# A change to a kernel

A Trainium2 kernel in raw Bass. Each change is traced through the code before it is run; then its result is given, and at the end why.

## The inputs

From the reference program:

~~~python
D_MODEL = 1024
BATCH = 1
SEQ = 1024
DEPTH = 1
DEC_BATCH = 8
DEC_SEQ = 4
PAST_LEN = 8192
PAGE_SIZE = 128
GROUP_DIM = 64
W_A = 6 * GROUP_DIM
W_B = 4 * GROUP_DIM
W_C = 6 * GROUP_DIM
D_MIX = W_A + W_B + W_C
D_IN = 2 * W_A + W_B + 3 * W_C
CONV_A_WIDTH = 31
CONV_A_HIST = CONV_A_WIDTH - 1
POOL_WINDOWS = (2, 4, 8, 16)
POOL_GROUP = W_B // len(POOL_WINDOWS)
POOL_HIST = max(POOL_WINDOWS) - 1
CONV_C_WIDTH = 3
CONV_C_HIST = CONV_C_WIDTH - 1
N_EXPERT_GROUPS = 4
EXPERTS_PER_GROUP = 4
N_EXPERTS = N_EXPERT_GROUPS * EXPERTS_PER_GROUP
TOP_K = 2
D_EXPERT = 512
LN_EPS = 1e-5
DEEPNORM_ALPHA = (2 * DEPTH) ** 0.25
DEEPNORM_BETA = (8 * DEPTH) ** -0.25
kernel_name = 'hybrid_conv_pool_shortconv_hiermoe_step'
_drawn_inputs = setup_inputs
def setup_inputs(seed: int = 0) -> dict:
    key = jax.random.key(seed)
    ks = jax.random.split(key, 32)
    f = jnp.float32
    nrm = lambda k, shape, s: jax.random.normal(k, shape, f) * s
    L = DEPTH
    return {
        'x_prompt': nrm(ks[0], (BATCH, SEQ, D_MODEL), 1.0),
        'x_sample': nrm(ks[1], (DEC_BATCH, DEC_SEQ, D_MODEL), 1.0),
        'state_conv_a': nrm(ks[2], (L, DEC_BATCH, CONV_A_HIST, W_A), 0.5),
        'state_pool_b': nrm(ks[3], (L, DEC_BATCH, POOL_HIST, W_B), 1.0),
        'state_conv_c': nrm(ks[4], (L, DEC_BATCH, CONV_C_HIST, W_C), 0.5),
        'w_in': nrm(ks[5], (L, D_MODEL, D_IN), D_MODEL ** -0.5),
        'b_in': nrm(ks[6], (L, D_IN), 0.02),
        'conv_a_w': nrm(ks[7], (L, CONV_A_WIDTH, W_A), CONV_A_WIDTH ** -0.5),
        'conv_a_b': nrm(ks[8], (L, W_A), 0.02),
        'ln_a_g': 1.0 + nrm(ks[9], (L, W_A), 0.02),
        'ln_a_b': nrm(ks[10], (L, W_A), 0.02),
        'w_pool': nrm(ks[11], (L, len(POOL_WINDOWS), POOL_GROUP, POOL_GROUP), POOL_GROUP ** -0.5),
        'pool_scale': 1.0 + nrm(ks[12], (L, W_B), 0.1),
        'conv_c_w': nrm(ks[13], (L, CONV_C_WIDTH, W_C), CONV_C_WIDTH ** -0.5),
        'w_out': nrm(ks[14], (L, D_MIX, D_MODEL), DEEPNORM_BETA * D_MIX ** -0.5),
        'b_out': nrm(ks[15], (L, D_MODEL), 0.02),
        'ln1_g': 1.0 + nrm(ks[16], (L, D_MODEL), 0.02),
        'ln1_b': nrm(ks[17], (L, D_MODEL), 0.02),
        'w_router_group': nrm(ks[18], (L, D_MODEL, N_EXPERT_GROUPS), D_MODEL ** -0.5),
        'b_router_group': nrm(ks[19], (L, N_EXPERT_GROUPS), 0.01),
        'w_router_expert': nrm(ks[20], (L, D_MODEL, N_EXPERTS), D_MODEL ** -0.5),
        'b_router_expert': nrm(ks[21], (L, N_EXPERTS), 0.01),
        'w_gate': nrm(ks[22], (L, N_EXPERTS, D_MODEL, D_EXPERT), D_MODEL ** -0.5),
        'w_up': nrm(ks[23], (L, N_EXPERTS, D_MODEL, D_EXPERT), D_MODEL ** -0.5),
        'w_down': nrm(ks[24], (L, N_EXPERTS, D_EXPERT, D_MODEL), DEEPNORM_BETA * D_EXPERT ** -0.5),
        'ln2_g': 1.0 + nrm(ks[25], (L, D_MODEL), 0.02),
        'ln2_b': nrm(ks[26], (L, D_MODEL), 0.02),
    }
def setup_inputs(seed=0):
    import zlib
    import numpy as np
    out = dict(_drawn_inputs(seed))
    spreads = {}
    factors = {'conv_a_b': 4.577,
     'ln_a_g': 20.035,
     'ln_a_b': 41.254,
     'b_out': 11.719,
     'b_router_group': 22.072,
     'b_router_expert': 20.41,
     'ln2_g': 21.992,
     'ln2_b': 21.958,
     'pool_scale': 3.786,
     'state_conv_c': 2.714}
    for name, (base, spread) in spreads.items():
        noise = np.random.default_rng([zlib.crc32(name.encode()), seed]).standard_normal(out[name].shape)
        drawn = base * np.exp(spread * noise) if base else spread * noise
        out[name] = __import__('jax').numpy.asarray(drawn.astype(out[name].dtype))
    for name, factor in factors.items():
        out[name] = (out[name] * factor).astype(out[name].dtype)
    return out
~~~

## The kernel

This version passes the check below. Parts that the changes do not touch are left out, as marked.

~~~python
from contextlib import ExitStack
import concourse.bass as bass
from concourse import mybir
F32 = mybir.dt.float32
F32R = mybir.dt.float32r
BF16 = mybir.dt.bfloat16
I32 = mybir.dt.int32
U32 = mybir.dt.uint32
ALU = mybir.AluOpType
ACT = mybir.ActivationFunctionType
AX = mybir.AxisListType.X
ds = bass.ds
P = 128
D = 1024
SEQ, DECB, DECT = 1024, 8, 4
NS = DECB * DECT
TOK = SEQ + NS
KD = D // P
NT = (TOK + P - 1) // P
GRP = TOK // 3
LASTP = SEQ - 2 * GRP
# ... lines 22 to 28 left out
NG, EPG = 4, 4
NE = NG * EPG
# ... lines 31 to 34 left out
MAXT = (2 * TOK + NE * (P - 1)) // P
NTAB = MAXT + 3
# ... lines 37 to 39 left out
LA, LAS = HA + SEQ, HA + DECT
EXTA = CA * (LA + DECB * LAS)
LB, LBS = HB + SEQ, HB + DECT
LC, LCS = HC + SEQ, HC + DECT
# ... lines 44 to 55 left out
def build(nc, x_prompt, x_sample, st_a, st_b, st_c, w_in, b_in, conv_a_w, conv_a_b, ln_a_g, ln_a_b,
# ... lines 57 to 59 left out
    acc_dram = nc.dram_tensor("sum_rows", (TOK + P, D), F32).ap()
    first_dram = nc.dram_tensor("first_store", (P, 1), F32).ap()
    xp, xs = x_prompt[0], x_sample.rearrange("b t d -> (b t) d")
    yp, ys = y_p[0], y_s.rearrange("b t d -> (b t) d")
    with ExitStack() as ctx:
# ... lines 65 to 67 left out
        def S(name):
            if name not in sems:
                sems[name] = ctx.enter_context(nc.semaphore(name))
            return sems[name]
# ... lines 72 to 79 left out
        NTI = sb("NTI", [P, 2 * NE], I32)
# ... lines 81 to 90 left out
        wrt = const(KD * (NG + NE))
        brt = const(NG + NE)
        winv, wmin, tpos, rcnt = const(CB), const(CB), const(HB + 1), const(CB * (HB + 1))
        epsc, zc = const(1), const(1)
        def pcol(block):
            return pcB[:, block:block + 1] if isinstance(block, int) else pcB[:, ds(block, 1)]
# ... lines 97 to 123 left out
        def mx(n):
            a = moff[0]
            moff[0] += n
            assert moff[0] <= KD * TOK
            return MIX[:, a:a + n]
# ... lines 129 to 137 left out
        rstd = [wpool[:, 195 + 18 * q:196 + 18 * q] for q in range(2)]
        nmr = [wpool[:, 196 + 18 * q:197 + 18 * q] for q in range(2)]
        ig = mx(P)
        it = mx(NTAB)
        tokid = mx(NT + 1)
        dsc = mx(EPG)
        iint = mx(P).bitcast(I32)
        g9 = [mx(NT) for _ in range(10)]
        g36 = [mx(NT * NG).rearrange("p (i c) -> p i c", i=NT) for _ in range(8)]
        OHB = mx(2 * NT * NE).rearrange("p (k i e) -> p k i e", k=2, i=NT)
        OH1, OH2 = (OHB[:, k].rearrange("p i (g j) -> p i g j", g=NG) for k in range(2))
        prod = mx(NT * NE).rearrange("p (i g j) -> p i g j", i=NT, g=NG)
        Mb = mx(NT * NE // 2).bitcast(BF16).rearrange("p (i e) -> p i e", i=NT)
        ntf, inc, exc, ci, ci2 = (mx(NE) for _ in range(5))
        r18 = [mx(2 * NT).rearrange("p (k i) -> p k i", k=2) for _ in range(6)]
        wgt = mx(2 * NT).rearrange("p (k i) -> p k i", k=2)
        wpart = [mx(2 * NT).bitcast(BF16).rearrange("p (h k i) -> p h k i", h=2, k=2) for _ in range(2)]
        wrem = [mx(2 * NT).rearrange("p (k i) -> p k i", k=2) for _ in range(2)]
        ohp = RAW[:, OFF_BC:OFF_BC + NT * P].bitcast(BF16).rearrange("p (k i m) -> p k i m", k=2, i=NT)
        oht = RAW[:, OFF_BC + NT * P:OFF_BC + NT * (P + 2 * NTAB)].bitcast(BF16
                  ).rearrange("p (k i h m) -> p k i h m", k=2, i=NT, h=2)
        ohe = RAW[:, OFF_BC + NT * (P + 2 * NTAB):OFF_BC + NT * (P + 4 * NTAB)
                  ].rearrange("p (k i m) -> p k i m", k=2, i=NT)
        tabf = mx(2 * NTAB)
        table = mx(NTAB).bitcast(U32)
        idxc = mx(1).bitcast(U32)
        otw = mx(3 * NT * NTAB).bitcast(BF16).rearrange("p (k i h m) -> p k i h m", k=2, i=NT, h=3)
# ... lines 165 to 174 stand in the diff
        out_a = RAW[:, OFF_STAGE:OFF_STAGE + 3 * WA].rearrange("p (s n) -> p s n", s=3)
        out_b = F2[:, 0:3 * WB].rearrange("p (s n) -> p s n", s=3)
        out_ap, out_c = (F2[:, TOK + i * WA:TOK + (i + 1) * WA] for i in range(2))
        out_cp = RAW[:, OFF_STAGE + 3 * WA:OFF_STAGE + 4 * WA]
        stdev = [F2[:, 2 * TOK + g * GRP:2 * TOK + (g + 1) * GRP] for g in range(3)]
        wsum_p = [mix[:, 5 + i] for i in range(2)]
        wsum_s = [RAW[:, OFF_STAGE + i * DECB * LBS:OFF_STAGE + (i + 1) * DECB * LBS]
                  .rearrange("p (b t) -> p b t", b=DECB) for i in range(2)]
        prods = [(mix[:, 5 + c], F2[:, TOK:2 * TOK], mix[:, 6 + c] if c < CC - 1 else gs) for c in range(CC)]
        PER_A, PER_B = P // LAS, P // LBS
        squares = F2[:, 3 * TOK:4 * TOK].rearrange("p (c t) -> p c t", c=CA)
        sample_prod = mix[:, 7, 0:DECT * DECB * TAPS].rearrange("p (t b j) -> p t b j", t=DECT, b=DECB)
        vec_rows = MIX[:, 0:2 * P].rearrange("p (s n) -> p s n", s=2)
        hist_a = MIX[:, 2 * P:2 * P + 2 * WA].rearrange("p (s n) -> p s n", s=2)
        hist_b = MIX[:, 2 * P + 2 * WA:2 * P + 2 * WA + WB]
        hist_c = MIX[:, 2 * P + 2 * WA + WB:2 * P + 3 * WA + WB]
        jobs = ([(f"m{g}", "centred", 3 * (g + 1)) for g in range(3)]
                + [("a0", "state_out_a", 1), ("a1", "state_out_a", 2), ("v0", "stdev_a", 1),
                   ("a2", "state_out_a", 3), ("a3", "state_out_a", 4), ("v1", "stdev_a", 2),
                   ("c0", "state_out_bc", 1), ("c1", "state_out_bc", 2), ("v2", "stdev_a", 3),
                   ("p00", "pool_out", 1), ("p10", "pool_out", 2), ("b01", "state_out_bc", 4), ("b2", "state_out_bc", 5)]
                + [(f"p{c}{g}", "pool_out", CB * g + c + 1) for g in range(1, 3) for c in range(CB)])
        job_no = {name: j for j, (name, _, _) in enumerate(jobs)}
        MB = {name: 6 + j % 2 for j, (name, _, _) in enumerate(jobs)}
        def misc_ready(eng, name):
            eng.wait_ge(S("misc_done"), job_no[name] + 1)
        def conv_steps(eng, c):
# ... lines 202 to 204 left out
                eng.wait_ge(S("sample_conv"), 2 * c)
            for t in range(DECT):
                eng.tensor_tensor(sample_prod[:, t], aS[:, c, :, t:t + TAPS], w_all, ALU.mult
                                  ).then_inc(S("sample_taps"), 1)
            sem, base = S("conv_taps"), 2 * TAPS * c
            accs = (bank(6), bank(7))
            outs = (mix[:, c, 0:512], mix[:, c, 512:SEQ])
            for j in range(TAPS):
                w = pcA[:, j * CA + c:j * CA + c + 1]
                ins_ = (aP[:, c, j:j + 512], aP[:, c, j + 512:j + SEQ])
                for h in range(2):
                    if j == 0:
                        if c > 0:
                            eng.wait_ge(sem, base - 1 + h)
                        ins = eng.tensor_scalar(accs[h], ins_[h], w, pcol(COL_CB + c), ALU.mult, ALU.add)
                    else:
                        eng.wait_ge(sem, base + 2 * (j - 1) + h + 1)
                        ins = eng.scalar_tensor_tensor(accs[h] if j < TAPS - 1 else outs[h], ins_[h], w, accs[h],
                                                       ALU.mult, ALU.add)
                    ins.then_inc(sem, 1)
                    if j == 1 and h == 1:
                        tail = mix[:, c, SEQ:]
                        eng.wait_ge(S("sample_taps"), DECT * (c + 1))
                        eng.tensor_reduce(tail.rearrange("p (b t) -> p t b", b=DECB), sample_prod, AX, ALU.add
                                          ).then_inc(S("sample_conv"), 1)
                    if j == 2 and h == 1:
                        eng.wait_ge(S("sample_conv"), 2 * c + 1)
# ... lines 232 to 239 stand in the diff
            return (xg if NORMS[k] == NT else x1c[NORMS[k]])[0:norm_rows(k)]
        def normed(k):
            b = 2 if k % 2 == 0 else 0
            return PS[0:norm_rows(k), b:b + 2, :].rearrange("p b n -> p (b n)")
        def x_bank(i):
            return 2 + 2 * (i % 3)
        def group_of(i):
            return (i * P + rows_of(i) - 1) // GRP
        N_U, N_C, N_BG = 2 * CA, 2 * CA + CB, 2 * CA + CB + 2 * CC
        def wait_lo(eng, e, u):
            eng.wait_ge(S("unit_lo"), 6 * e + u + 1)
        def lo_unit(eng, e, u):
            _h, l = unit_parts(u)
            eng.wait_ge(S("unit_hi"), 6 * e + u + 1)
            eng.tensor_tensor(by_row(u, l), raw_rows(u), by_row(u, unit_parts(u)[0].bitcast(F32)), ALU.subtract
                              ).then_inc(S("unit_lo"), 1)
        def unit_parts(u):
            if u < 4:
                return wo[:, 0, 2 * u:2 * u + 2, :], wo[:, 1, 2 * u:2 * u + 2, :]
            return wd[:, 0, 2 * (u - 4):2 * (u - 3), :], wd[:, 1, 2 * (u - 4):2 * (u - 3), :]
        def unit_raw(u):
            return unit[u].rearrange("p (k n) -> p k n", k=2)
        def raw_rows(u):
            if u < 4:
                return unit[u].rearrange("p (s k f) -> p k s f", s=2, k=2)
            return unit_raw(u)
        def by_row(u, part):
            return part.rearrange("p k (s f) -> p k s f", s=2) if u < 4 else part
        def first_last(eng, e):
            return [eng.value_load(NTI[0:1, ds(e + h * NE, 1)], min_val=0, max_val=MAXT - 1) for h in range(2)]
        def expert_tiles(eng, tile):
            eng.wait_ge(S("counts_ready"), 2)
            def one(e, splits):
                first, last = first_last(eng, e)
                with eng.If(first < last):
                    with eng.Fori(first, last) as t:
                        tile(t, e, False)
                tile(last, e, splits)
            with eng.Fori(0, NE - 1) as e:
                one(e, True)
            one(NE - 1, None)
        def load_unit(sp, e, u):
            if u < 4:
                for h, w in enumerate((w_gate, w_up)):
                    src = w[0, ds(e, 1)].rearrange("a (p k) f -> p (a k) f", p=P)[:, 2 * u:2 * u + 2, :]
                    sp.dma_start(unit[u][:, h * D:(h + 1) * D].rearrange("p (k f) -> p k f", k=2), src
                                 ).then_inc(S(f"unit_raw{u}"), 16)
            else:
                v = u - 4
                src = w_down[0, ds(e, 1), v * 2 * P:(v + 1) * 2 * P, :].rearrange("a (p k) n -> p (a k) n", k=2)
# ... lines 290 to 301 left out
        def _(sp):
# ... lines 303 to 305 left out
            def load_w(n, q, block_):
                src = w_in[0, :, ds(block_ * P, P)].rearrange("(k p) m -> p k m", p=P)
# ... lines 308 to 380 left out
            for i in range(NT):
                sp.wait_ge(S("x1_ready"), i + 1)
                M = rows_of(i)
                sp.dma_start(x1_dram[i * P:i * P + M, :], trow[(i + 2) % 3][0:M]).then_inc(S("x1_stored"), 16)
                sp.dma_start(acc_dram[i * P:i * P + M, :], trow[(i + 2) % 3][0:M]).then_inc(S("sum_stored"), 16)
                if i == 0:
                    sp.dma_start(x1_dram[TOK:TOK + P, :], trow[2]).then_inc(S("pad_stored"), 16)
                    sp.dma_start(acc_dram[TOK:TOK + P, :], trow[2]).then_inc(S("pad_stored"), 16)
                    sp.wait_ge(S("pad_stored"), 32)
                if i + 3 < NT:
                    sp.wait_ge(S("x1_stored"), 16 * (i + 1))
                    sp.wait_ge(S("sum_stored"), 16 * (i + 1))
                    sp.wait_ge(S("x1_turned"), i + 1)
                    load_t(i + 3)
                if i == 0:
                    for u in range(4):
                        sp.wait_ge(S("wo_lo"), u + 1)
                        load_unit(sp, 0, u)
            sp.wait_ge(S("mix_lo"), NT)
            for u in (4, 5):
                load_unit(sp, 0, u)
            def load_expert(e):
                for u in range(6):
                    wait_lo(sp, e - 1, u)
                    load_unit(sp, e, u)
            load_expert(1)
            with sp.Fori(2, NE) as e:
                load_expert(e)
            for u in range(6):
                wait_lo(sp, NE - 1, u)
# ... lines 411 to 426 stand in the diff
            def then(ins):
                pool.wait_ge(own.sem, own(ins))
            own(pool.memset(ident, 0.0))
            own(pool.memset(ones, 1.0))
            own(pool.memset(TRI[:, :, :], 1.0))
            own(pool.memset(wpool, 0.0))
            own(pool.memset(epsc, EPS))
            for a, hist in ((aP, HA), (bP, HB), (cP, HC)):
                own(pool.memset(a[:, :, 0:hist], 0.0))
            own(pool.iota(tpos, [[1, HB + 1]], base=1, channel_multiplier=0, allow_small_or_imprecise_dtypes=True))
            pool.wait_ge(own.sem, own.n)
            pool.affine_select(out=ident, in_=ident, compare_op=ALU.not_equal, fill=1.0, base=0,
                               pattern=[[-1, P]], channel_multiplier=1).then_inc(S("ident_ready"), 1)
            pool.affine_select(out=TRI[:, 0, :], in_=TRI[:, 0, :], compare_op=ALU.is_gt, fill=0.0, base=0,
                               pattern=[[1, P]], channel_multiplier=-1).then_inc(S("ident_ready"), 1)
            def win_lo(n, q):
                pool.wait_ge(S("win_hi"), n + 1)
                pool.tensor_tensor(win[:, q, 1], wraw[q].rearrange("p (k m) -> p k m", k=KD),
                                   win[:, q, 0].bitcast(F32), ALU.subtract).then_inc(S("win_lo"), 1)
            def gate_mul(m, n, P_, S_, c, hist):
                pool.wait_ge(S("projected"), n)
                pool.wait_ge(S("history_in"), 4)
                p_, s_ = P_[:, ds(c, 1), hist:hist + SEQ], S_[:, ds(c, 1), :, hist:hist + DECT]
                pool.tensor_tensor(p_, p_, gs[:, 0:SEQ].rearrange("p (a t) -> p a t", a=1), ALU.mult
                                   ).then_inc(S("gate_mul"), 1)
                pool.tensor_tensor(s_, s_, gs[:, SEQ:].rearrange("p (a b t) -> p a b t", a=1, b=DECB), ALU.mult
                                   ).then_inc(S("gate_mul"), 1)
# ... lines 454 to 461 left out
            pool.dma_start(wrt.rearrange("p (k c) -> p k c", k=KD)[:, :, NG:NG + NE],
                           w_re[0].rearrange("(k p) c -> p k c", p=P)).then_inc(S("router_in"), 16)
            pool.dma_start(brt[:, 0:NG], b_rg[0:1, :].to_broadcast((P, NG))).then_inc(S("router_in"), 16)
            pool.dma_start(brt[:, NG:], b_re[0:1, :].to_broadcast((P, NE))).then_inc(S("router_in"), 16)
# ... lines 466 to 471 left out
            def window_sum(c, i):
# ... lines 473 to 477 left out
                sums(pool.tensor_tensor(t[i % 2][:, lo:LB], a[:, lo:LB], a[:, lo - step:LB - step], ALU.add))
                sums(pool.tensor_tensor(u[i % 2][:, :, lo:LBS], b[:, :, lo:LBS], b[:, :, lo - step:LBS - step],
                                        ALU.add))
            def minus_token(c):
                pool.wait_ge(sums.sem, sums.n)
                m = mix[:, CA + c]
                for h in range(2):
# ... lines 485 to 487 left out
                    pool.tensor_tensor(m[r, 0:HB + 1], t[h][r, HB:2 * HB + 1], rc[r, c], ALU.mult
# ... lines 489 to 491 left out
                pool.tensor_tensor(m[:, 0:SEQ], m[:, 0:SEQ], bP[:, c, HB:], ALU.subtract).then_inc(S("pooled"), 1)
                ms = m[:, SEQ:].rearrange("p (b t) -> p b t", b=DECB)
                pool.tensor_tensor(ms, ms, bS[:, c, :, HB:], ALU.subtract).then_inc(S("pooled"), 1)
            def short_conv(c):
                o, p1, p2 = prods[c]
                pool.wait_ge(S("tap_products"), c + 1)
                pool.tensor_tensor(o, o, p1, ALU.add).then_inc(S("short_conv"), 1)
                pool.wait_ge(S("short_conv"), 2 * c + 1)
                pool.tensor_tensor(o, o, p2, ALU.add).then_inc(S("short_conv"), 1)
# ... lines 501 to 527 left out
            pool.wait_ge(S("mix_lo"), NT)
            for dst, n, base, step, mult in ((ig, P, 0, 1, 0), (it, NTAB, 0, 1, 0), (tokid[:, 0:NT], NT, -TOK, P, 0),
                                             (tokid[:, NT:], 1, 0, 0, 1), (dsc, EPG, EPG, -1, 0),
                                             (padc, 1, TOK, 0, 1)):
                own2(pool.iota(dst, [[step, n]], base=base, channel_multiplier=mult,
                               allow_small_or_imprecise_dtypes=True))
            pool.memset(epso, EPS / ALPHA ** 2).then_inc(S("tail_eps"), 1)
            pool.memset(carrier[:, 1:2], 0.0).then_inc(S("y_copied"), 1)
            pool.wait_ge(S("y_copied"), 1)
            pool.wait_ge(S("pad_stored"), 32)
            pool.wait_ge(S("sum_stored"), 16 * NT)
            pool.dma_start(first_dram, carrier[:, 1:2]).then_inc(S("y_stored"), 16)
            def index(t):
                pool.tensor_copy(idxc, table[:, ds(t, 1)]).then_inc(S("index_copied"), 1)
            def gather(t):
                pool.wait_ge(S("index_copied"), t + 1)
                pool.tensor_tensor(carrier[:, 0:1], epsc, epsc, ALU.add)
                pool.indirect_dma_start(xg, None, x1_dram, bass.IndirectOffsetOnAxis(ap=idxc, axis=0),
                                        bounds_check=TOK - 1, oob_is_err=False
                                        ).then_inc(S("rows_in"), 16)
            pool.wait_ge(S("table_ready"), 1)
            index(0)
            pool.wait_ge(S("x1_stored"), 16 * NT)
            gather(0)
            pool.wait_ge(S("rows_in"), 16)
            index(1)
            pool.wait_ge(S("xe_turned"), 1)
# ... lines 555 to 560 stand in the diff
                pool.wait_ge(S("scatter_index"), t + 1)
                pool.tensor_tensor(carrier[:, 2:3], epsc, epsc, ALU.add).then_inc(S("sums_ready"), 1)
                pool.wait_ge(S("rows_in"), 16 * t + 32)
                pool.tensor_tensor(carrier[:, 3:4], epsc, epsc, ALU.add)
# ... lines 565 to 571 stand in the diff
                    return
                pool.wait_ge(S("xe_turned"), t + 2)
                gather(t + 2)
                pool.wait_ge(S("y_stored"), 16 * t + 16)
                pool.tensor_copy(scat, table[:, ds(t, 1)]).then_inc(S("scatter_index"), 1)
                pool.wait_ge(S("scatter_index"), t + 1)
                pool.wait_ge(S("y_copied"), t + 2)
                pool.tensor_tensor(carrier[:, 3:4], epsc, epsc, ALU.add)
                pool.indirect_dma_start(acc_dram, bass.IndirectOffsetOnAxis(ap=scat, axis=0), yrow, None,
                                        compute_op=ALU.add).then_inc(S("y_stored"), 16)
# ... lines 582 to 601 stand in the diff
                act.wait_ge(S(f"win_raw{q}"), 16 * ((n - q) // 2 + 1) if isinstance(n, int) else (n - q) * 8 + 16)
                act.activation(win[:, q, 0], wraw[q].rearrange("p (k m) -> p k m", k=KD), ACT.Copy
                               ).then_inc(S("win_hi"), 1)
            win_hi(0, 0)
            def x_hi(i, M):
                act.wait_ge(S("x_turned"), i + 1)
                for h in range(2):
                    act.activation(xT[:, 0, 4 * h:4 * h + 4, ds(i * P, M)],
                                   bank(x_bank(i) + h).rearrange("p (k m) -> p k m", k=4)[:, :, 0:M], ACT.Copy
                                   ).then_inc(S("x_hi"), 1)
            for i in range(NT):
                x_hi(i, rows_of(i))
            win_hi(1, 1)
            def evacuate(n, q, col_, func, dst_p, dst_s):
                act.wait_ge(S("multiplied"), n + 1)
                b = pcol(col_)
                for g in range(2):
                    act.activation(dst_p(g * GRP, GRP), bank(3 * q + g, GRP), func, bias=b)
                act.activation(dst_p(2 * GRP, LASTP), bank(3 * q + 2, LASTP), func, bias=b)
                act.activation(dst_s, bank(3 * q + 2, GRP)[:, LASTP:].rearrange("p (b t) -> p b t", b=DECB),
                               func, bias=b).then_inc(S("projected"), 1)
            def to_ext(n, q, col_, P_, S_, c, hist, func=ACT.Identity):
                evacuate(n, q, col_, func,
                         lambda a, m: P_[:, ds(c, 1), hist + a:hist + a + m].rearrange("p a t -> p (a t)"),
                         S_[:, ds(c, 1), :, hist:hist + DECT].rearrange("p a b t -> p (a b) t"))
            def to_gs(n, q, col_, func):
                evacuate(n, q, col_, func, lambda a, m: gs[:, a:a + m],
                         gs[:, SEQ:].rearrange("p (b t) -> p b t", b=DECB))
# ... lines 630 to 643 left out
            def window_scale(c):
                act.wait_ge(S("window_sums"), 4 if c == 0 else 12)
                m = mix[:, CA + c]
                for h in range(2):
                    r = slice(64 * h, 64 * h + 64)
                    w = winv[r, c:c + 1]
                    act.activation(m[r, HB + 1:SEQ], wsum_p[h][r, 2 * HB + 1:LB], ACT.Copy, scale=w)
                    mm = act.activation(m[r, SEQ:].rearrange("p (b t) -> p b t", b=DECB), wsum_s[h][r, :, HB:],
                                        ACT.Copy, scale=w)
                mm.then_inc(S("window_scaled"), 1)
            def tap_products(c):
# ... lines 655 to 657 left out
                for j in range(3):
                    w = pcol(COL_CW + j * CC + c)
                    act.activation(prods[c][j][:, 0:SEQ], cP[:, c, j:j + SEQ], ACT.Copy, scale=w)
                    mm = act.activation(prods[c][j][:, SEQ:].rearrange("p (b t) -> p b t", b=DECB),
# ... lines 662 to 702 left out
            def deviation(g):
                misc_ready(act, f"v{g}")
                act.activation(stdev[g], bank(MB[f"v{g}"], GRP), ACT.Sqrt, bias=epsc, scale=1.0 / WA
# ... lines 706 to 765 left out
            for i in range(NT):
# ... lines 767 to 774 left out
                act.activation(sd[i % 2][0:M], mv[i % 2][0:M, 1:2], ACT.Sqrt, bias=epsc[0:M]).then_inc(S("stdev1"), 1)
# ... lines 776 to 782 left out
                    turn_copy(i - 1)
            for u in (1, 2):
                hi_unit(0, u)
            turn_copy(NT - 1)
            hi_unit(0, 3)
            act.wait_ge(S("logits_less"), 1)
            act.activation(g36[4], g36[3], ACT.Exp).then_inc(S("exps"), 1)
            act.wait_ge(S("logits_less"), 2)
            act.activation(g9[5], g9[4], ACT.Exp).then_inc(S("exps"), 1)
            for u in (4, 5):
                hi_unit(0, u)
            def xe_hi(t):
                act.wait_ge(S("xe_turned"), t + 1)
                act.activation(xe[:, 0], PS[:, 2:4, :].rearrange("p b (k m) -> p (b k) m", k=4), ACT.Copy
                               ).then_inc(S("xe_hi"), 1)
            for h, sem in enumerate(("half_turned", "xe_turned")):
                act.wait_ge(S(sem), 1)
                act.activation(xe[:, 0, 4 * h:4 * h + 4], bank(2 + h).rearrange("p (k m) -> p k m", k=4), ACT.Copy
                               ).then_inc(S("half_hi" if h == 0 else "xe_hi"), 1)
            def y_copy(t):
                act.wait_ge(S("unit_used"), 6 * t + 6)
                act.wait_ge(S("y_stored"), 16 * t + 16)
                act.wait_ge(S("gates_ready"), 1)
                act.activation(yrow, PS[:, 5:7, :].rearrange("p b n -> p (b n)"), ACT.Copy,
                               scale=gates[:, ds(t, 1)]).then_inc(S("y_copied"), 1)
            def norms_last(t):
                act.wait_ge(S("hidden"), 2 * t + 2)
# ... lines 810 to 816 stand in the diff
                    act.wait_ge(S("norm2"), 2 * (k + 1))
                    if k >= 2:
                        act.wait_ge(S("out_scaled"), k - 1)
                    act.activation(normed(k), r, ACT.Identity, bias=nmr[q][0:M], scale=rstd[q][0:M]
                                   ).then_inc(S("out_normed"), 1)
            def tile(t, e, last):
                act.wait_ge(S("first_half"), t + 1)
                act.activation(hid[:, 0:256], bank(0)[:, 0:256], ACT.Silu).then_inc(S("silu_done"), 1)
                if last:
                    for u in (0, 1):
                        act.wait_ge(S("unit_used"), 6 * t + u + 1)
                        hi_unit(e + 1, u)
                act.wait_ge(S("hid_turned"), 2 * t + 1)
                act.activation(he[:, 0, 0:2, :], bank(4)[:, 0:256].rearrange("p (k m) -> p k m", k=2), ACT.Copy
                               ).then_inc(S("he_hi"), 1)
                act.wait_ge(S("unit_used"), 6 * t + 4)
                act.activation(hid[:, 256:512], bank(1)[:, 0:256], ACT.Silu).then_inc(S("silu_done"), 1)
                if last is not None:
                    xe_hi(t + 1)
                act.wait_ge(S("hid_turned"), 2 * t + 2)
                act.activation(he[:, 0, 2:4, :], bank(4)[:, 256:512].rearrange("p (k m) -> p k m", k=2), ACT.Copy
                               ).then_inc(S("he_hi"), 1)
                if last:
                    for u in (2, 3):
                        hi_unit(e + 1, u)
                if last is None:
                    norms_last(t)
                    return
                y_copy(t)
                if last:
# ... lines 847 to 851 left out
        def _(dve):
# ... lines 853 to 864 left out
            def x_lo(i, M):
                for h in range(2):
                    dve.wait_ge(S("x_hi"), 2 * i + h + 1)
                    dve.tensor_tensor(xT[:, 1, 4 * h:4 * h + 4, ds(i * P, M)],
                                      bank(x_bank(i) + h).rearrange("p (k m) -> p k m", k=4)[:, :, 0:M],
                                      xT[:, 0, 4 * h:4 * h + 4, ds(i * P, M)].bitcast(F32), ALU.subtract
# ... lines 871 to 887 left out
            for g in range(3):
                misc_ready(dve, f"m{g}")
                for c in range(CA):
                    m = mix[:, c, g * GRP:(g + 1) * GRP]
                    dve.scalar_tensor_tensor(m, bank(MB[f"m{g}"], GRP), -1.0 / WA, m, ALU.mult, ALU.add
                                             ).then_inc(S("centred"), 1)
            def norm_a(g):
# ... lines 895 to 897 left out
                for c in range(CA):
                    m = mix[:, c, g * GRP:(g + 1) * GRP]
                    dve.tensor_tensor(m, m, stdev[g], ALU.mult).then_inc(S("ln_a_norm"), 1)
            def short_mul(c, groups=range(3)):
                dve.wait_ge(S("short_conv"), 2 * (c + 1))
                for g in groups:
# ... lines 904 to 908 left out
                    dve.scalar_tensor_tensor(m, bank(3 * (c % 2) + g, GRP), pcol(BLK_BG + c), m, ALU.add, ALU.mult
# ... lines 910 to 931 left out
            def scales(i, sem):
# ... lines 933 to 936 left out
                dve.scalar_tensor_tensor(nmr[q][0:M], mv[q][0:M, 0:1], -1.0, rstd[q][0:M], ALU.mult, ALU.mult
                                         ).then_inc(S("norm" + sem), 1)
            def logits(i):
                M = rows_of(i)
                dve.wait_ge(S("routed"), i + 1)
                dve.tensor_tensor(L[0:M, i, :], bank(6, NG + NE, M), brt[0:M], ALU.add).then_inc(S("logits"), 1)
            for i in range(NT):
# ... lines 944 to 946 left out
                dve.scalar_tensor_tensor(r, r, ALPHA, bc_bo[0:M], ALU.mult, ALU.add).then_inc(S("residual"), 1)
                dve.wait_ge(S("residual"), i + 1)
                dve.wait_ge(S("out_multiplied"), i + 1)
                for h in range(2):
                    dve.tensor_tensor(r[:, h * 512:(h + 1) * 512], bank(out_bank(i, h), rows=M),
                                      r[:, h * 512:(h + 1) * 512], ALU.add).then_inc(S("out_taken"), 1)
# ... lines 953 to 960 left out
                dve.tensor_tensor(r, r, bc_g1[0:M], ALU.mult).then_inc(S("x1_scaled"), 1)
                dve.wait_ge(S("x1_scaled"), i + 1)
                dve.tensor_tensor(r, r, bc_b1[0:M], ALU.add).then_inc(S("x1_ready"), 1)
# ... lines 964 to 967 left out
            def do(ins):
                dve.wait_ge(step.sem, step(ins))
# ... lines 970 to 977 left out
            def first_max(v, top, eq, ohv, m):
                do(dve.tensor_reduce(top, v, AX, ALU.max))
                do(dve.tensor_tensor(eq, v, over(top, NG), ALU.is_equal))
                do(dve.tensor_tensor(eq, eq, last4(dsc), ALU.mult))
# ... lines 982 to 987 left out
            do(dve.tensor_tensor(prod, E.rearrange("p i (g j) -> p i g j", g=NG),
                                 ohg.rearrange("p i (g o) -> p i g o", o=1).to_broadcast((P, NT, NG, EPG)), ALU.mult))
            do(dve.tensor_reduce(esel, prod.rearrange("p i g j -> p i j g"), AX, ALU.add))
            first_max(esel, v1, eq, oh1, m9)
            do(dve.scalar_tensor_tensor(esel2, oh1, -3.0e38, esel, ALU.mult, ALU.add))
            first_max(esel2, v2, eq, oh2, m9)
            dve.tensor_tensor(dv, v2, v1, ALU.subtract).then_inc(S("logits_less"), 1)
            for OH, oh in ((OH1, oh1), (OH2, oh2)):
                do(dve.tensor_tensor(OH, ohg.rearrange("p i (g o) -> p i g o", o=1).to_broadcast((P, NT, NG, EPG)),
                                     oh.rearrange("p i (o j) -> p i o j", o=1).to_broadcast((P, NT, NG, EPG)), ALU.mult))
            flat = [o.rearrange("p i g j -> p i (g j)") for o in (OH1, OH2)]
            do(dve.tensor_tensor(Mb, flat[0], flat[1], ALU.add))
            for lo in range(NS, P, 32):
                dve.memset(Mb[lo:lo + 32, NT - 1, :], 0.0).then_inc(S("choices"), 1)
            dve.wait_ge(S("ranked"), 1)
            counts_ps = bank(7)[:, NT * NE:(NT + 1) * NE]
            ciI, ci2I = ci.bitcast(I32), ci2.bitcast(I32)
            do(dve.tensor_scalar(ciI, counts_ps, float(P - 1), None, ALU.add))
            do(dve.tensor_scalar(ci2I, ciI, 7, None, ALU.logical_shift_right))
            do(dve.tensor_scalar(ntf, ci2I, 1.0, None, ALU.max))
            do(dve.tensor_tensor_scan(inc, ones[:, 0:NE], ntf, 0.0, ALU.mult, ALU.add))
            do(dve.tensor_tensor(exc, inc, ntf, ALU.subtract))
            dve.tensor_copy(NTI[:, 0:NE], exc).then_inc(S("counts_ready"), 1)
            dve.tensor_scalar(NTI[:, NE:2 * NE], inc, -1.0, None, ALU.add).then_inc(S("counts_ready"), 1)
            ri, rhi, rlo, rlf, tcol, slf = r18
            rk = bank(7, NT * NE).rearrange("p (i e) -> p i e", i=NT)
            key = prod.rearrange("p i g j -> p i (g j)")
            do(dve.scalar_tensor_tensor(key, exc.rearrange("p (o e) -> p o e", o=1).to_broadcast((P, NT, NE)), float(P),
                                        rk, ALU.mult, ALU.add))
            do(dve.tensor_tensor(OHB, OHB, key.rearrange("p (k i) e -> p k i e", k=1).to_broadcast((P, 2, NT, NE)),
                                 ALU.mult))
            do(dve.tensor_reduce(slf, OHB, AX, ALU.add))
# ... lines 1020 to 1025 left out
            do(dve.tensor_scalar(slf, rlf, -1.0, tokid[:, NT:], ALU.mult, ALU.add))
            dve.wait_ge(S("x1_ready"), NT)
            four = (P, 2, NT, NTAB)
            do(dve.tensor_tensor(ohe, it.rearrange("p (k i m) -> p k i m", k=1, i=1).to_broadcast(four),
                                 tcol.rearrange("p k (i m) -> p k i m", m=1).to_broadcast(four), ALU.is_equal))
            do(dve.tensor_tensor(oht[:, :, :, 0, :], ohe, tokid[:, 0:NT].rearrange("p (k i m) -> p k i m", k=1, m=1
                                                                                   ).to_broadcast(four), ALU.mult))
            do(dve.tensor_tensor(oht[:, :, :, 1, :], ohe, slf.rearrange("p k (i m) -> p k i m", m=1).to_broadcast(four),
                                 ALU.mult))
# ... lines 1035 to 1039 left out
            do(dve.tensor_reduce(gsum, ge, AX, ALU.add))
            do(dve.reciprocal(gp, gsum))
            do(dve.tensor_scalar(rs, ex, ALPHA, ALPHA, ALU.mult, ALU.add))
            do(dve.reciprocal(rs, rs))
            do(dve.tensor_tensor(wgt[:, 0], rs, gp, ALU.mult))
            do(dve.tensor_tensor(wgt[:, 1], wgt[:, 0], ex, ALU.mult))
            dve.wait_ge(S("table_sum"), 1)
            do(dve.tensor_copy(tabf, bank(6, 2 * NTAB)))
            dve.scalar_tensor_tensor(table, tabf[:, 0:NTAB], padc, tabf[:, NTAB:], ALU.add, ALU.add
                                     ).then_inc(S("table_ready"), 1)
            part = [wpart[0][:, 0], wpart[0][:, 1], wpart[1][:, 0]]
            do(dve.tensor_copy(part[0], wgt))
            do(dve.tensor_tensor(wrem[0], wgt, part[0], ALU.subtract))
            do(dve.tensor_copy(part[1], wrem[0]))
            do(dve.tensor_tensor(part[2], wrem[0], part[1], ALU.subtract))
            for h in range(3):
                dve.tensor_tensor(otw[:, :, :, h, :], ohe,
                                  part[h].rearrange("p k (i m) -> p k i m", m=1).to_broadcast(four), ALU.mult
                                  ).then_inc(S("gate_hot"), 1)
            lo_unit(dve, 0, 1)
            lo_unit(dve, 0, 2)
            def xe_lo(t):
                dve.wait_ge(S("xe_hi"), t + 1)
                dve.tensor_tensor(xe[:, 1], PS[:, 2:4, :].rearrange("p b (k m) -> p (b k) m", k=4),
                                  xe[:, 0].bitcast(F32), ALU.subtract).then_inc(S("xe_lo"), 1)
            for h, sem in enumerate(("half_hi", "xe_hi")):
                dve.wait_ge(S(sem), 1)
                ins = dve.tensor_tensor(xe[:, 1, 4 * h:4 * h + 4], bank(2 + h).rearrange("p (k m) -> p k m", k=4),
                                        xe[:, 0, 4 * h:4 * h + 4].bitcast(F32), ALU.subtract)
            ins.then_inc(S("xe_lo"), 1)
            dve.wait_ge(S("gate_sum"), 1)
# ... lines 1071 to 1081 stand in the diff
                dve.wait_ge(S("out_normed"), k + 1)
                dve.tensor_tensor(norm_row(k), normed(k), bc_g2[0:norm_rows(k)], ALU.mult
                                  ).then_inc(S("out_scaled"), 1)
            def norms_last(t):
                dve.wait_ge(S("ln2_rows"), 32)
                for k, i in enumerate(NORMS):
                    q, M, r = k % 2, norm_rows(k), norm_row(k)
                    if i == NT:
                        dve.wait_ge(S("last_rows"), 16)
                        dve.wait_ge(S("y_copied"), t + 2)
                        dve.tensor_tensor(r, r, yrow, ALU.add).then_inc(S("last_added"), 1)
                        dve.wait_ge(S("last_added"), 1)
                    else:
                        dve.wait_ge(S(f"x1_back{i}"), 16)
                    stats(k, r, "2")
                    if k > 0:
                        finish(k - 1)
                    dve.wait_ge(S("stdev2"), k + 1)
                    dve.reciprocal(rstd[q][0:M], sd[q][0:M]).then_inc(S("norm2"), 1)
                    dve.wait_ge(S("norm2"), 2 * k + 1)
                    dve.tensor_scalar(nmr[q][0:M], mv[q][0:M, 0:1], rstd[q][0:M], -1.0, ALU.mult, ALU.mult
                                      ).then_inc(S("norm2"), 1)
                finish(NT)
                for k in (NT - 1, NT):
                    M, r = norm_rows(k), norm_row(k)
                    dve.wait_ge(S("out_scaled"), k + 1)
                    dve.wait_ge(S("out_ready"), k)
                    dve.tensor_tensor(r, r, bc_b2[0:M], ALU.add).then_inc(S("out_ready"), 1)
            def tile(t, e, last):
                def hidden(h):
                    dve.wait_ge(S("silu_done"), 2 * t + h + 1)
                    v = hid[:, h * 256:(h + 1) * 256]
                    dve.tensor_tensor(v, v, bank(h)[:, 256:512], ALU.mult).then_inc(S("hidden"), 1)
# ... lines 1115 to 1120 left out
                if last:
# ... lines 1122 to 1124 left out
                if last:
                    lo_unit(dve, e + 1, 1)
                he_lo(1)
                if last is None:
# ... lines 1129 to 1131 left out
                if last:
# ... lines 1133 to 1136 left out
        def _(pe):
# ... lines 1138 to 1253 left out
            project(N_BG + 1, 1, ((mean(0), mean(1)), (mean(2), state_a(0)), (state_a(1), variance(0)),
                                  (state_a(2), state("a3", CA, lambda c: aP[:, c, SEQ:])), (variance(1),),
                                  (state("c0", CC, lambda c: sequences(cS, c, 0, DECB)),
                                   state("c1", CC, lambda c: cP[:, c, SEQ:])), (variance(2),)))
            pe.wait_ge(S("short_done"), 3)
            def project_last():
                pe.wait_ge(S("win_lo"), NCH)
                between = {1: (state("b01", CB, lambda c: sequences(bS, c, 0, nb0),
                                     lambda c: sequences(bS, c, nb0, DECB - nb0)),),
                           2: (state("b2", CB, lambda c: bP[:, c, SEQ:]),),
# ... lines 1264 to 1281 left out
            def route(i):
# ... lines 1283 to 1287 left out
                for c in range(KD):
                    mm = pe.matmul(bank(6, NG + NE, M), x1T[:, c, 0:M], wrt[:, c * 20:(c + 1) * 20],
# ... lines 1290 to 1327 left out
            rk = bank(7, NT * NE)
            mflat = Mb.rearrange("p i e -> p (i e)")
            pe.matmul(rk, TRI[:, 0, :], mflat, start=True, stop=False, skip_group_check=True)
            for i in range(NT - 1):
                n = NT - 1 - i
                pe.matmul(rk.rearrange("p (i e) -> p i e", i=NT)[:, i + 1:, :], TRI[:, 1, :],
                          Mb[:, i:i + 1, :].to_broadcast((P, n, NE)), start=False, stop=(i == NT - 2),
                          skip_group_check=True)
            for i in range(NT):
                mm = pe.matmul(bank(7)[:, NT * NE:(NT + 1) * NE], TRI[:, 1, :], Mb[:, i, :],
                               start=(i == 0), stop=(i == NT - 1), skip_group_check=True)
            mm.then_inc(S("ranked"), 1)
            for c in range(2):
                pe.wait_ge(S("one_hot"), c + 1)
                for i in range(NT):
                    M = rows_of(i)
                    mm = pe.matmul(bank(6, 2 * NTAB), ohp[0:M, c, i], oht[0:M, c, i].rearrange("p h m -> p (h m)"),
                                   start=(c + i == 0), stop=(c == 1 and i == NT - 1))
            mm.then_inc(S("table_sum"), 1)
            def turn_xe(t):
                pe.wait_ge(S("rows_in"), 16 * t + 16)
                for c in range(KD):
                    mm = turn(bank(2 + c // 4)[:, (c % 4) * P:(c % 4 + 1) * P], xg[:, c:D:KD], P)
# ... lines 1351 to 1355 left out
            for c in range(2):
                for i in range(NT):
# ... lines 1358 to 1360 left out
                    mm = pe.matmul(bank(7, 3 * NTAB), ohp[0:M, c, i], otw[0:M, c, i].rearrange("p h m -> p (h m)"),
# ... lines 1362 to 1364 left out
            for c in range(KD):
                mm = turn(bank(2 + c // 4)[:, (c % 4) * P:(c % 4 + 1) * P], xg[:, c:D:KD], P)
# ... lines 1367 to 1369 left out
            def tile(t, e, last):
# ... lines 1371 to 1386 left out
                if last is not None:
                    turn_xe(t + 1)
                pe.wait_ge(S("he_lo"), 2 * t + 1)
                pe.wait_ge(S("y_copied"), t + 1)
# ... lines 1391 to 1409 left out
_OUTS = [(1, SEQ, D), (DECB, DECT, D), (1, 1, HA, WA), (1, DECB, HA, WA), (1, 1, HB, WB), (1, DECB, HB, WB),
# ... lines 1411 to 1427 left out
~~~

## The check

Each version is built for the chip and then run in the instruction-level simulator with its race detector on. The run must end, and the outputs must be finite and agree with the reference within bounds. A version can fail by a data race, a semaphore race, a deadlock, NaN or inf, wrong values, a read of memory that it has not written, or a refusal by the build. The simulator fills memory that was never written with NaN and refuses most reads of bytes that still belong to an earlier tile.

## Change 1, to the kernel above

~~~diff
--- before.py
+++ after.py
@@ -165,10 +165,9 @@
         gatep = mx(3 * NTAB)
         gates = mx(NTAB)
         padc = mx(1)
-        scat, scat_s = (mx(1).bitcast(U32) for _ in range(2))
-        table_s = mx(NTAB).bitcast(U32)
+        scat = mx(1).bitcast(U32)
         epso, warm = mx(1), mx(1)
-        carrier = mx(4)
+        carrier = mx(5)
         xg, yrow, hid = F2[:, 0:D], F2[:, TOK:TOK + D], F2[:, 2 * TOK:2 * TOK + F]
         x1c = [RAW[:, i * D:(i + 1) * D] for i in range(8)] + [RAW[:, OFF_BC:OFF_BC + D]]
         bc_g2, bc_b2 = RAW[:, OFF_BC + D:OFF_BC + 2 * D], RAW[:, OFF_BC + 2 * D:OFF_BC + 3 * D]
@@ -232,8 +231,9 @@
                         eng.tensor_scalar(tail, tail, pcol(COL_CB + c), None, ALU.add).then_inc(S("sample_conv"), 1)
         def out_bank(i, h):
             return ((3, 7), (0, 1))[i % 2][h]
-        LAST_AT = 5
-        NORMS = list(range(LAST_AT)) + [NT] + list(range(LAST_AT, NT))
+        EARLY = 5
+        NORMS = list(range(EARLY)) + [NT, NT - 1] + list(range(EARLY, NT - 1))
+        LAST_AT = EARLY
         def norm_rows(k):
             return P if NORMS[k] == NT else rows_of(NORMS[k])
         def norm_row(k):
@@ -411,16 +411,20 @@
             sp.dma_start(bc_g2, ln2_g[0:1, :].to_broadcast((P, D))).then_inc(S("ln2_rows"), 16)
             sp.dma_start(bc_b2, ln2_b[0:1, :].to_broadcast((P, D))).then_inc(S("ln2_rows"), 16)
             sp.wait_ge(S("sums_ready"), 1)
-            for i in range(NT):
+            for i in NORMS:
+                if i == NT:
+                    sp.wait_ge(S("last_summed"), 16)
+                    continue
                 M = rows_of(i)
                 sp.dma_start(x1c[i][0:M], acc_dram[i * P:i * P + M, :]).then_inc(S(f"x1_back{i}"), 16)
             for k, i in enumerate(NORMS):
                 if i < NT:
                     sp.wait_ge(S("out_ready"), k + 1)
                     sp.dma_start(ys if i == NT - 1 else yp[i * P:(i + 1) * P, :], x1c[i][0:rows_of(i)]
-                                 ).then_inc(S("stored"), 16)
-            sp.wait_ge(S("last_stored"), 32)
-            sp.wait_ge(S("stored"), 16 * NT)
+                                 ).then_inc(S("early_stored" if i < EARLY else "stored"), 16)
+            sp.wait_ge(S("early_stored"), 16 * EARLY)
+            sp.wait_ge(S("stored"), 16 * (NT - EARLY))
+            sp.wait_ge(S("last_stored"), 16)
         @block.gpsimd
         def _(pool):
             own = Tally(S("pool_setup"))
@@ -555,6 +559,10 @@
             gather(1)
             pool.wait_ge(S("rows_in"), 32)
             index(2)
+            def add_shift(k):
+                M, r = norm_rows(k), norm_row(k)
+                pool.wait_ge(S("out_scaled"), k + 1)
+                pool.tensor_tensor(r, r, bc_b2[0:M], ALU.add).then_inc(S("out_ready"), 1)
             def finish_last(t):
                 pool.wait_ge(S("y_stored"), 16 * t + 16)
                 pool.tensor_copy(scat, table[:, ds(t, 1)]).then_inc(S("scatter_index"), 1)
@@ -565,7 +573,13 @@
                 pool.indirect_dma_start(xg, None, acc_dram, bass.IndirectOffsetOnAxis(ap=scat, axis=0),
                                         bounds_check=TOK - 1, oob_is_err=False
                                         ).then_inc(S("last_rows"), 16)
-                pool.tensor_copy(scat_s, table_s[:, ds(t, 1)]).then_inc(S("sample_index"), 1)
+                pool.wait_ge(S("ln2_rows"), 32)
+                add_shift(0)
+                pool.wait_ge(S("last_rows"), 16)
+                pool.wait_ge(S("y_copied"), t + 2)
+                pool.tensor_tensor(carrier[:, 4:5], epsc, epsc, ALU.add)
+                pool.indirect_dma_start(acc_dram, bass.IndirectOffsetOnAxis(ap=scat, axis=0), yrow, None,
+                                        compute_op=ALU.add).then_inc(S("last_summed"), 16)
             def tile(t, e, last):
                 if last is None:
                     finish_last(t)
@@ -582,20 +596,14 @@
                 pool.wait_ge(S("rows_in"), 16 * t + 48)
                 index(t + 3)
             pool.wait_ge(S("counts_ready"), 2)
-            pool.wait_ge(S("sample_table"), 1)
+            _first, last = first_last(pool, NE - 1)
             expert_tiles(pool, tile)
-            pool.wait_ge(S("ln2_rows"), 32)
-            for k in range(NT + 1 - 2):
-                M, r = norm_rows(k), norm_row(k)
-                pool.wait_ge(S("out_scaled"), k + 1)
-                pool.tensor_tensor(r, r, bc_b2[0:M], ALU.add).then_inc(S("out_ready"), 1)
+            for k in range(1, NT + 1 - 2):
+                add_shift(k)
             pool.wait_ge(S("out_ready"), LAST_AT + 1)
-            pool.wait_ge(S("sample_index"), 1)
-            pool.wait_ge(S("stored"), 16 * NT)
+            pool.wait_ge(S("early_stored"), 16 * EARLY)
             pool.indirect_dma_start(yp, bass.IndirectOffsetOnAxis(ap=scat, axis=0), xg, None,
-                                    bounds_check=SEQ - 1, oob_is_err=False).then_inc(S("last_stored"), 16)
-            pool.indirect_dma_start(ys, bass.IndirectOffsetOnAxis(ap=scat_s, axis=0), xg, None,
-                                    bounds_check=NS - 1, oob_is_err=False).then_inc(S("last_stored"), 16)
+                                    bounds_check=EARLY * P - 1, oob_is_err=False).then_inc(S("last_stored"), 16)
         @block.scalar
         def _(act):
             def win_hi(n, q):
@@ -810,7 +818,7 @@
                 act.activation(warm, epso, ACT.Sqrt).then_inc(S("tail_warm"), 1)
                 for k in range(NT + 1):
                     q, M, r = k % 2, norm_rows(k), norm_row(k)
-                    if k == LAST_AT:
+                    if k == 2:
                         y_copy(t)
                     act.wait_ge(S("stats2"), k + 1)
                     act.activation(sd[q][0:M], mv[q][0:M, 1:2], ACT.Sqrt, bias=epso[0:M]).then_inc(S("stdev2"), 1)
@@ -1071,11 +1079,6 @@
             do(dve.tensor_copy(gatep, bank(7, 3 * NTAB)))
             do(dve.tensor_tensor(gates, gatep[:, 2 * NTAB:], gatep[:, NTAB:2 * NTAB], ALU.add))
             dve.tensor_tensor(gates, gates, gatep[:, 0:NTAB], ALU.add).then_inc(S("gates_ready"), 1)
-            do(dve.tensor_scalar(tabf[:, 0:NTAB], tabf[:, 0:NTAB], padc, None, ALU.add))
-            do(dve.tensor_tensor(tabf[:, 0:NTAB], tabf[:, 0:NTAB], tabf[:, NTAB:], ALU.add))
-            do(dve.tensor_scalar(tabf[:, NTAB:], tabf[:, 0:NTAB], float(SEQ), 4096.0, ALU.is_lt, ALU.mult))
-            dve.scalar_tensor_tensor(table_s, tabf[:, 0:NTAB], -float(SEQ), tabf[:, NTAB:], ALU.add, ALU.add
-                                     ).then_inc(S("sample_table"), 1)
             for u in (3, 4, 5):
                 lo_unit(dve, 0, u)
             def finish(k):
~~~

### Trace

1. Hunks in order.
 - Buffers: `scat_s` and `table_s` go; `carrier` grows from 4 to 5 columns.
 - Order: `NORMS` becomes [0,1,2,3,4,9,8,5,6,7] with NT = 9; `LAST_AT` stays 5 and `EARLY` is 5.
 - SP: loads follow `NORMS`, with a wait on `last_summed` 16 at entry 9; stores split into `early_stored` and `stored`; `last_stored` drops from 32 to 16.
 - Pool: new `add_shift(k)`; `finish_last` runs `add_shift(0)`, then a scatter-add of `yrow` into `acc_dram`.
 - Pool end: the `sample_table` wait goes, a `first_last` read comes, shifts run for k = 1..7, and one scatter to `yp` has bound 639.
 - ScalarE: `y_copy(t)` moves from k == 5 to k == 2.
 - VectorE: the `table_s` computation goes.

2. Sizes. TOK = 1056, so tile 8 has 32 rows. MAXT = 4144 // 128 = 32 and NTAB = 35. The `mx` area loses 1 + 35 columns and gains 1, so `moff` falls and its assert holds. `carrier[:, 4:5]` is inside the five columns. The new operands `x1c[0]`, `bc_b2` and `epsc` are fp32 in SBUF, legal for GpSimd.

3. Removed names. `table_s` and `scat_s` were read by the old copy into `scat_s` and the `ys` scatter, both gone. The waits that go are `sample_table` 1, `sample_index` 1 and `stored` 16·NT. `table` still comes under `table_ready`, and `gates` under `gates_ready`. The pair from `first_last(pool, NE - 1)` is read after `counts_ready` 2; its `last` is used by no printed line, since `tile` has its own parameter of that name.

4. Can the last tile deadlock? Pool increments `sums_ready`, which lets SP issue loads 0 to 4. VectorE takes k = 0 on `x1_back0`; ScalarE gives `stdev2` 1, then `out_normed` 1 after `norm2` 2. VectorE k = 1 runs `stats`, then `finish(0)`, giving `out_scaled` 1, so `add_shift(0)` runs. ScalarE finishes k = 1 and reaches `y_copy(t)`, which needs `unit_used` 6t+6 and `y_stored` 16t+16. The first comes from matmuls fed by work before `norms_last`; the second Pool has already waited for. `y_copied` reaches t+2, Pool issues the add, `last_summed` reaches 16, and SP loads 8, 5, 6, 7. VectorE needs `x1_back8` only at k = 6. No cycle.

5. Counts at the end. Pool raises `out_ready` for k = 0..7, to 8; VectorE waits for 8 at k = 8 and 9 at k = 9, ending at 10. SP stores five early tiles, 80, and four late ones, 64 = 16·(9−5). Its wait at k = 9 is for `out_ready` 10. Pool's scatter waits for `out_ready` 6, past the xg shift at k = 5. The numbers agree.

6. Does any row lose its last contribution? Tiles 5 to 8 are loaded after `last_summed`, so they hold it, the sample rows included. Rows 0 to 639 are stored first, and after `early_stored` 80 the scatter overwrites the last tile's own rows from `xg`, which got `yrow` at k = 5. Indices from 640 up, padding rows too, are dropped by `bounds_check=EARLY * P - 1`. The intended values are right.

7. `yrow` and PSUM. `y_copy` at k = 2 reads banks 5 and 6; `normed` uses banks 2–3 for even k and 0–1 for odd k. The earlier scatter's read of `yrow` is closed by `y_stored` 16t+16. VectorE's read of `yrow` beside the new DMA is read against read. Nothing collides.

8. `xg` and `scat`. The gather into `xg` must finish before the add changes `acc_dram`: `pool.wait_ge(S("last_rows"), 16)` stands before it. `scat` is written once and read by three DMAs, all after `scatter_index` t+1. Ordered.

9. The new write to `acc_dram` against SP's early loads. SP issues `sp.dma_start(x1c[i][0:M], acc_dram[i * P:i * P + M, :])` for i = 0..4 on `sums_ready` 1 alone. Pool's accumulate may write any row named by `scat`, so rows 0..639 are within reach. Which waits put the five reads before the write?
 - Load 0: `add_shift(0)` needs `out_scaled` 1, which follows `x1_back0`.
 - Load 1: `finish(0)` stands after `stats(1)`, which follows `x1_back1`.
 - Loads 2, 3, 4: the remaining candidate is `y_copied` t+2. ScalarE runs `if k == 2: y_copy(t)` before `act.wait_ge(S("stats2"), k + 1)`, so it has seen `stats2` 2 only, and no `x1_back2`.
 Neither `ln2_rows` nor `last_rows` follows those loads: the gather is on Pool's queue, the loads on SP's.

10. Could queue order close it? The Trainium skill's DMA page says that nothing orders DMAs across the 16 engines and that the full completion semaphore is the ordering available; it also warns that nothing guards an accumulate's bytes against another access. The waits on `x1_back2` to `x1_back4` sit in VectorE at k = 2, 3, 4, after everything Pool needs. At the old place, k == 5, `stats2` 5 would have covered all five loads. The move to k == 2 therefore leaves rows 256..639 of `acc_dram` read and written unordered.

11. Is it harmless? A raced row is overwritten later by the `xg` scatter, so the numbers survive; the two accesses are still unordered. Whether real rows meet depends on routing: if expert 15 has at most 128 choices, its last tile holds all its tokens and some fall in 256..639. If it has more, the last tile holds the highest-ranked ones, which may all lie later. The counts are not on the page.

12. The `yp` scatter has the same shape. It waits for `early_stored` but not for `stored` of tiles 5 to 7. The bound 639 keeps its actual rows apart from 640..1023, so this closes if rows are judged by their indices; a judgement by whole tensor would report it too.

13. Weighing. Waits, counts, values and space hold. The one fault found is the scatter-add into `acc_dram` against loads 2, 3 and 4, which no semaphore orders. The forecast is a data race; the remaining doubt is whether the drawn routing makes the rows overlap and how indirect rows are judged.

Verdict before the run: it fails with a data race (chance of passing: 30 in 100).

### Result

The version failed with a data race.

~~~text
RaceCondition: Single-core race (core 0)
WRITE(sum_rows) without proper synchronization with prior op READ(sum_rows) that updates x1_back4 to 16, but this WRITE only waited on x1_back4 >= 0. Both are SDMA packets (numbered per (queue, engine) ring, over the whole run, in the order their producers registered them): prior is packets on HWDGE queue of SP (qSPDynamicHW) engines 0,1,2,3,4,5,6,7,8,9,10,11,12,13,14,15 (#266 on engine 0); current is packet #62 on SWDGE queue 0 (qPoolDynamic) engine 0: different DMA queues, and nothing but a waited semaphore orders packets across queues. Remedy: wait the earlier DMA's semaphore before issuing [cut]
Prior Instruction I-346 :  SP DMACopy out=[dt.float32@RAW_set+4096:[[11264, 128], [1, 1024]]] in=[dt.float32@sum_rows_set+524288:[[1024, 128], [1, 1024]]] queue=qSPDynamicHW mode=Copy oob_is_err=True cce_op=AluOpType.bypass single_packet=False ant_dge_precooked=True  update:S[x1_back4]+=16
Current Instruction I-797 :  PL DMACopy out=[dt.float32@sum_rows_set:[[1024, 1184], [1, 1024]]] in=[dt.float32@F2_set+1056:[[4224, 128], [1, 1024]], dt.uint32@MIX_set+6753:[[8448, 128], [1, 1]], R[Pool_last_index_795]] queue=qPoolDynamic mode=Copy oob_is_err=True cce_op=AluOpType.add single_packet=False ant_dge_precooked=False  update:S[last_summed]+=16
~~~

## Trying a fix

Step 9 found this fault. The prior READ, I-346, is load 4 into `x1c[4]`; the current WRITE, I-797, is Pool's scatter-add counted on `last_summed`, which saw `x1_back4` only at 0. Pool must wait for all five early loads; `y_copy` can stay at `k == 2`.

~~~diff
--- before.py
+++ after.py
@@ -578,4 +578,6 @@
                 pool.wait_ge(S("last_rows"), 16)
                 pool.wait_ge(S("y_copied"), t + 2)
+                for i in range(EARLY):
+                    pool.wait_ge(S(f"x1_back{i}"), 16)
                 pool.tensor_tensor(carrier[:, 4:5], epsc, epsc, ALU.add)
                 pool.indirect_dma_start(acc_dram, bass.IndirectOffsetOnAxis(ap=scat, axis=0), yrow, None,
~~~

Each `x1_back{i}` reaches 16 once its load has landed, so the add follows every early read. SP issues those loads after `sums_ready`, which Pool has already raised, and waits for `last_summed` only afterwards: no cycle, and no count changes. The remaining risk is the `yp` scatter, unordered against the stores of tiles 5 to 7; it passes if rows are judged by their indices under the bound 639. Chance of passing: 77 in 100.

The patched version passed the check.

The pass confirms the cause; the patched version was not run on a chip. "Pool must wait for all five early loads" is too wide: step 9 already orders 0 and 1, so those waits add no order. The patch cures the fault for the check and gives up only the add's overlap with loads 2 to 4.

## Why change 1 failed

The deciding rule is that only a waited semaphore orders DMA packets across queues; the message says so and the Trainium skill's DMA page agrees. Before the change, nothing wrote `acc_dram` after `sums_ready`: `finish_last` had waited for `y_stored` 16t+16, and the last tile's `yrow` was added to `xg` alone.

By the code a chip's outputs would likely survive (not run): the other access is only a read, the normalisation is per row, and every early row the add touches is rewritten from `xg` after `early_stored` 80.

On a chip. Only the checker objects to this; by the code and the pages no harm to the result on a chip follows (not run).

The trace in hindsight. The forecast was right. Steps 9 and 10 decided it, and they hold.

Step 11 left open whether the rows meet, since the routing counts are not printed. The checker reports the pair, though the message does not show whether it judged by rows or by the printed whole-tensor pattern of 1184 rows. Step 12's doubt about the `yp` scatter beside the stores of tiles 5 to 7 is settled for the checker: the patched version keeps both and passes. Step 4's account of `unit_used` rested on left-out matmul lines.

To carry over. When a change adds a DMA write to a DRAM tensor that another queue is loading, list each load and find the waited semaphore that covers it. If a step such as `y_copy` is also moved earlier, recount which loads its semaphore still implies.
